# Strictly causal stick-breaking attention, gated convolution and a gated feed-forward block

A Trainium2 kernel in Tile, and a series of changes to it. Each change is traced through the code, then its result is given.

The kernel normalizes 1024 tokens, projects them to queries, keys, values and a gated convolution branch, and then runs attention over eight heads, an output projection and a feed-forward stage. Most products are split into high and low float32r parts, which `mm3` adds up in one PSUM group. In attention, ScalarE writes sigmoid(-z) into `nb` and sigmoid(z) into `wt`, VectorE scans `nb` backwards into running products, and GpSimd multiplies each weight by the product of `nb` over the keys between it and its query. The code up to attention is a list of operations in `Plan`, each with a key, an `after` list and the tokens it takes; a token's index names the PSUM bank, buffer or scratch region it stands for. Tile dependencies, slot releases and the order pinned by `in_order` then fix what each engine waits for.

## The inputs

The reference program's inputs, by name, type and shape:

~~~text
x: float32 [1, 1024, 1024]
norm1_g: float32 [1, 1024]
w_in: float32 [1, 1024, 2560]
q_norm_g: float32 [1, 64]
k_norm_g: float32 [1, 64]
conv_dw_w: float32 [1, 31, 512]
conv_dw_b: float32 [1, 512]
conv_ln_g: float32 [1, 512]
conv_ln_b: float32 [1, 512]
w_out: float32 [1, 1024, 1024]
norm2_g: float32 [1, 1024]
w_up: float32 [1, 1024, 5632]
ffn_dw_w: float32 [1, 3, 2816]
ffn_dw_b: float32 [1, 2816]
w_down: float32 [1, 2816, 1024]
~~~

## The kernel

This version passes the check below. Parts that the changes do not touch are left out, as marked.

~~~python
from contextlib import ExitStack
import concourse.bass as bass
import concourse.tile as tile
from concourse import mybir
from concourse._compat import with_exitstack
from concourse.masks import make_identity
F32 = mybir.dt.float32
F32R = mybir.dt.float32r
BF16 = mybir.dt.bfloat16
AF = mybir.ActivationFunctionType
ALU = mybir.AluOpType
AX = mybir.AxisListType
PSUM = bass.MemoryType.PSUM
P = 128
S = 1024
D = 1024
NT = S // P
ND = D // P
H = 8
DH = 64
CW = 512
KC = 31
DFF = 2816
NF = DFF // P
KF = 3
EPS = 1e-6
BIG = 1e30
FIRST_STAGE = 220.0
LEAD_LOAD, LEAD_W = 17.0, 11.0
LN_AT = 165.0
PAIRS = [1, 2, 2, 2, 2, 2]
AHEAD = 4
ORDERED = (mybir.EngineType.PE, mybir.EngineType.DVE, mybir.EngineType.Activation, mybir.EngineType.Pool)
HORIZON, PATIENCE = 3.0, 200
AHEAD_Z, AHEAD_SCAN = 1.7, 0.9
QK_FROM, QK_TO = -3.0, 7.0
CONV_FROM, CONV_TO = 7.0, 31.0
EARLY = 4.0
W_SHIFT = 0.5
WA_FROM = 30.5
FIRST = 7.0
N_DN = 20
class Plan:
    HAND_OVER, POOL_HAND_OVER = 60, 130
    class Token:
        def __init__(self, name):
            self.name, self.users, self.index, self.turn, self.only = name, [], None, None, None
    class Op:
        __slots__ = ("cost", "emit", "key", "after", "takes", "end", "engine", "n", "kb")
    def __init__(self, slots, in_turn):
        self.in_turn, self.given, self.taken = in_turn, {}, {}
        self.free = {name: [(0.0, i) for i in range(n)] for name, n in slots.items()}
        self.ops, self.tokens = [], []
    def token(self, name, free=False):
        t = Plan.Token(name)
        if name in self.in_turn and not free:
            t.turn = self.given.get(name, 0)
            self.given[name] = t.turn + 1
        self.tokens.append(t)
        return t
# ... lines 61 to 66 left out
    def add(self, cost, *args):
        if not isinstance(cost, dict):
            cost, args = {cost: args[0]}, (lambda eng, f=args[1]: f(),) + args[2:]
        op = Plan.Op()
        op.cost, op.emit, op.key = cost, args[0], args[1]
        op.after = list(args[2]) if len(args) > 2 else []
        op.takes = list(args[3]) if len(args) > 3 else []
        op.end, op.engine, op.n, op.kb = None, None, len(self.ops), 512
        self.ops.append(op)
        return op
# ... lines 77 to 177 left out
):
# ... lines 179 to 187 left out
    def f32(ap):
        return ap.bitcast(F32)
    cst = ctx.enter_context(tc.tile_pool(name="cst", bufs=1))
    ps_ctx = ExitStack()
    ps_ = ps_ctx.enter_context(tc.tile_pool(name="ps", bufs=1, space=PSUM, reuse_waits="tile"))
    def bank(token, shape, name, dt=F32):
        return ps_.tile(shape, dt, tag=f"{token.name}{token.index}", name=name)
    dram = ctx.enter_context(tc.tile_pool(name="dram", bufs=1, space=bass.MemoryType.DRAM))
    x_part = [dram.tile([P, D], F32, tag=f"xp{t}", name=f"x_part{t}") for t in range(NT)]
    conv_d = [dram.tile([P, 2, ND // 2, S // 2], F32, tag=f"conv{n}", name=f"conv_d{n}") for n in range(2)]
    x2_d = [dram.tile([P, D], F32, tag=f"x2{t}", name=f"x2_d{t}") for t in range(NT)]
    act_d = [dram.tile([P, S], F32, tag=f"act{f}", name=f"act_d{f}") for f in range(NF)]
    def const(shape, dt, name):
        return cst.tile(shape, dt, tag=name, name=name)
    const([P, 8], F32, "pad")
    small = ctx.enter_context(tc.tile_pool(name="small", bufs=1))
    mix_ctx = ExitStack()
    mixp = mix_ctx.enter_context(tc.tile_pool(name="mixp", bufs=1, reuse_waits="tile"))
    attn_out = mixp.tile([P, ND // 2, S], F32, tag="attn_out", name="attn_out")
    made = attn_out[:, 1, :P]
    make_identity(nc, made)
    ident_b = const([P, P], BF16, "ident_b")
    nc.vector.tensor_copy(ident_b, made)
    ident_r = const([P, P], F32R, "ident_r")
    nc.vector.tensor_copy(ident_r, made)
    ident = f32(ident_r)
    zero_b = const([P, P], BF16, "zero_b")
    nc.vector.memset(zero_b, 0.0)
    mask_b = const([P, P], BF16, "mask_b")
    nc.gpsimd.affine_select(mask_b, zero_b, pattern=[[-1, P]], base=0, channel_multiplier=1,
                            compare_op=ALU.is_gt, fill=-BIG)
    expo = const([P, 16], F32, "expo")
    nc.vector.memset(expo, -0.5)
    cols_a = const([P, P], F32, "cols_a")
    cols_b = const([P, P], F32, "cols_b")
    NC = CW // P
    sizes = [("q", 1), ("k", 1), ("cb", NC), ("lg", NC), ("lb", NC), ("fb", NF), ("fw", KF * NF)]
    at, n_rows = {}, 0
    for name, size in sizes:
        at[name] = n_rows
        n_rows += size
    qgain = const([P, 1], F32, "qgain")
    def par(name, i):
        return cols_a[:, at[name] + i:at[name] + i + 1]
    def tap(c, j):
        return cols_b[:, j * NC + c:j * NC + c + 1]
    def tap_sum(c, i):
        return sums_b[:, i * NC + c:i * NC + c + 1]
    def rstd(dst, sums, scale):
        nc.gpsimd.tensor_scalar(dst, sums, scale, EPS, op0=ALU.mult, op1=ALU.add)
        nc.gpsimd.tensor_tensor(dst, dst, expo[:, :dst.shape[-1]], op=ALU.pow)
    def split(hi, lo, src, lo_engine=nc.vector):
        nc.scalar.copy(hi, src)
        lo_engine.tensor_tensor(lo, src, f32(hi), op=ALU.subtract)
    def mm3(ps, a_hi, a_lo, b_hi, b_lo, first, last):
        nc.tensor.matmul(ps, a_hi, b_hi, start=first, stop=False)
        nc.tensor.matmul(ps, a_hi, b_lo, start=False, stop=False)
        nc.tensor.matmul(ps, a_lo, b_hi, start=False, stop=last)
    HS = S // 2
    junk = const([P, DH], F32, "junk")
    qkv_ctx = ExitStack()
    qkvp = qkv_ctx.enter_context(tc.tile_pool(name="qkvp", bufs=1, reuse_waits="tile"))
    xs = []
    for tag, n in (("v0", 1), ("k0", 1), ("q0", 1), ("qk1", 2), ("v1", 1)):
        tile_of = qkvp.tile([P, n, 2, D], F32, tag=tag, name=f"x_{tag}")
# ... lines 253 to 255 left out
    convp = conv_ctx.enter_context(tc.tile_pool(name="convp", bufs=1, reuse_waits="tile"))
    hp_ctx, in_ctx = ExitStack(), ExitStack()
    wp = in_ctx.enter_context(tc.tile_pool(name="wp", bufs=1, side="right", reuse_waits="tile"))
    hp0 = in_ctx.enter_context(tc.tile_pool(name="hp0", bufs=1, side="right", reuse_waits="tile"))
    hp = hp_ctx.enter_context(tc.tile_pool(name="hp", bufs=1, side="right", reuse_waits="tile"))
    cp = conv_ctx.enter_context(tc.tile_pool(name="cp", bufs=1, side="right", reuse_waits="tile"))
    n_whl, n_raw_of = [0], [0]
    def whl(shape, dt, name, index=None):
# ... lines 264 to 266 left out
        return wp.tile(shape, dt, tag=f"whl{index}", name=name)
    def raw(shape, dt, name, index=None):
# ... lines 269 to 271 left out
        return wp.tile(shape, dt, tag=f"raw{index}", name=name)
    def wide(token, shape, name, dt=F32):
        if token.index < 2:
            return wp.tile(shape, dt, tag=f"raw{token.index}", name=name)
        return convp.tile(shape, dt, tag=f"co{token.index - 2}", name=name)
    for i in range(2):
        wp.tile([P, D], F32, tag=f"raw{i}", name=f"raw_first{i}")
    for i in range(8):
        wp.tile([P, D], F32, tag=f"whl{i}", name=f"whl_first{i}")
    for i in range(4):
        convp.tile([P, S], F32, tag=f"co{i}", name=f"co_first{i}")
    for i in range(4):
        cp.tile([P, KC - 1 + S], F32, tag=f"pad{i}", name=f"pad_first{i}")
    def squares(token, name):
        return cp.tile([P, 512], F32, tag=f"squares{token.index}", name=name)
    h_hi, h_lo = [], []
    for n in range(2):
        h_hi.append((hp if n else hp0).tile([P, ND, HS], F32R, tag=f"hh{n}", name=f"h_hi{n}"))
        h_lo.append(hp.tile([P, ND, HS], F32R, tag=f"hl{n}", name=f"h_lo{n}"))
# ... lines 291 to 298 left out
    def T(us):
        return (us - FIRST_STAGE) / 8.0
    def part_of(big_tile, i, words):
        return big_tile[:, i * words:(i + 1) * words]
    def in_order(start_at):
        last = {}
        for ins in nc.cur_bb.bb.instructions[start_at:]:
            if ins.engine in ORDERED:
                if ins.engine in last:
                    tc.add_manual_dep(ins, last[ins.engine].name, mybir.DependencyInfo(
# ... lines 309 to 311 left out
    idle = ps_.tile([P, 4, P], F32, tag="s2", name="idle")
# ... lines 313 to 316 left out
    def load_x(t, key):
        op = add("SP", 3500, lambda: nc.sync.dma_start(xs[t // 2][:, t % 2, :], x_t[t]), key)
        return op
    def norm_in(t, x, at_):
        xt = xs[t // 2][:, t % 2, :]
        d, r = {}, plan.token("norm")
        def square():
            d["sq"], d["rs"] = [small.tile([P, 1], F32, tag=f"{tag}{r.index}", name=f"{tag}{t}") for tag in ("sq", "rs")]
            nc.scalar.activation(attn_out[:, 1 + t % 2, :], xt, AF.Square, accum_out=d["sq"])
        a = add("ACT", 1300, square, T(at_), [x], [r])
        b = add("POOL", 1450, lambda: rstd(d["rs"], d["sq"], 1.0 / D), T(at_), [a])
        c = add("DVE", 1290, lambda: nc.vector.scalar_tensor_tensor(xt, xt, d["rs"], g1, op0=ALU.mult, op1=ALU.mult), T(at_), [b])
        r.users += [c]
        h_ready[t] = []
        for i in range(2):
            s = plan.token("s")
            def turn(i=i, s=s):
                d["pt", i] = bank(s, [P, 4, P], f"hT{t}_{i}")
                for k in range(4):
                    nc.tensor.transpose(d["pt", i][:, k, :], xt[:, (4 * i + k) * P:(4 * i + k + 1) * P], ident)
            where = (slice(None), slice(4 * i, 4 * i + 4), slice((t % 4) * P, (t % 4 + 1) * P))
            a = add("PE", 440, turn, T(at_ + 1), [c], [s])
            b = add("ACT", 600, lambda i=i, where=where: nc.scalar.copy(h_hi[t // 4][where], d["pt", i]), T(at_ + 1), [a])
            e = add("DVE", 690, lambda i=i, where=where: nc.vector.tensor_tensor(
                h_lo[t // 4][where], d["pt", i], f32(h_hi[t // 4][where]), op=ALU.subtract), T(at_ + 1), [b])
            s.users += [b, e]
            h_ready[t].append(e)
        norm_done.append(a)
    norm_done = []
    def weights(name, srcs, shape, at_, key=None):
# ... lines 347 to 353 left out
        def high():
            d["hi"], d["lo"] = [whl([P] + shape, F32R, f"{part}_{name}", r.index) for part, r in zip(("hi", "lo"), d["rooms"])]
            nc.scalar.copy(d["hi"], d["raw"])
# ... lines 357 to 362 left out
        return d
    def project_weights(part, blk, at_, keys_=(None, None)):
        col = {"q": 0, "k": 512, "v": 1024}[part] + blk * 256
        return [weights(f"{part}{blk}_{i}", [w_in_k[:, 4 * i:4 * i + 4, col:col + 256]], [4, 256], at_ + i, keys_[i]) for i in range(2)]
    def normalized(name, d, o, m, to, at_):
        r = plan.token("rs8")
        def out_of(eng):
            (nc.scalar.copy if eng == "ACT" else nc.vector.tensor_copy)(to(), d["ps"].rearrange("p t c -> p (t c)") if len(d["ps"].shape) == 3 else d["ps"])
        def square():
            d["sq"], d["rs"] = [small.tile([P, 8], F32, tag=f"{tag}8_{r.index}", name=f"{tag}_{name}") for tag in ("sq", "rs")]
            for i in range(8):
                nc.scalar.activation(junk, to()[:, i * DH:(i + 1) * DH], AF.Square, accum_out=d["sq"][:, i:i + 1])
        def scale():
            for i in range(8):
                group = to()[:, i * DH:(i + 1) * DH]
                nc.scalar.activation(group, group, AF.Copy, scale=d["rs"][:, i:i + 1])
        c = add({"ACT": 600, "DVE": 690}, out_of, T(at_), [m])
        o.users += [c]
        a = add("ACT", 3500, square, T(at_), [c], [r])
        b = add("POOL", 2700, lambda: rstd(d["rs"], d["sq"], 1.0 / DH), T(at_), [a])
        a = add("ACT", 1850, scale, T(at_), [b])
        r.users += [a]
        return a
    def project(part, blk, ws, pairs, ats):
        done.setdefault((part, blk), [])
        for pair, at_ in zip(pairs, ats):
            o, n, d, m = plan.token("o"), pair // 2, {}, None
            for i in range(2):
                t = 2 * pair + i
                tok = slice((t % 4) * P, (t % 4 + 1) * P)
                for kk in range(2):
                    def products(i=i, kk=kk, tok=tok, d=d, o=o, n=n, pair=pair):
                        if (part, blk) not in qkv:
                            qkv[part, blk] = qkvp.tile([P, NT, 256], F32, tag=f"{part}{blk}", name=f"{part}{blk}")
                        if i == kk == 0:
                            d["ps"] = bank(o, [P, 2, 256], f"{part}{blk}_{pair}")
                        w = ws[kk]
                        for k in range(4 * kk, 4 * kk + 4):
                            mm3(d["ps"][:, i, :], h_hi[n][:, k, tok], h_lo[n][:, k, tok], w["hi"][:, k % 4, :], w["lo"][:, k % 4, :],
                                k == 0, k == ND - 1)
                    m = add("PE", 1450, products, T(at_ + 3 * i + 1.5 * kk), [ws[kk]["ready"], h_ready[t][kk]] + ([m] if m else []) + (norm_done if (part, blk) != ("v", 0) else []), [] if m else [o])
                    for r in ws[kk]["rooms"]:
                        r.users += [m]
            if n:
                second_used.append(m)
            def dst(d=d, pair=pair):
                return qkv[part, blk][:, 2 * pair:2 * pair + 2, :]
            if part == "v":
                a = add({"ACT": 590, "DVE": 690}, lambda eng, d=d, dst=dst: (nc.scalar.copy if eng == "ACT" else nc.vector.tensor_copy)(
                    dst(), d["ps"]), T(at_ + 6), [m])
                o.users += [a]
                done[part, blk] += [a]
                continue
            done[part, blk].append(normalized(f"{part}{blk}_{pair}", d, o, m, lambda dst=dst: dst().rearrange("p t c -> p (t c)"), at_ + 6))
    HALF = (KC - 1) // 2
    NE = HALF + HS
    conv_done, co, co_tokens = [], {}, [plan.token("wt", free=True) for c in range(3)]
# ... lines 420 to 422 left out
    z_scratch = {"xsum": 0, "cacc": 2 * NE, "term": 2 * NE + 2 * HS}
    def scratch(token, words):
        at_ = z_scratch[token.name] + token.index * words
        return attn_out.rearrange("p c t -> p (c t)")[:, at_:at_ + words]
    def glu_weights(c, at_, key=None):
        return {part: weights(f"glu_{part}{c}", [w_in_k[:, :, base + c * P:base + (c + 1) * P]], [ND, P], at_ + i, key)
                for i, (part, base) in enumerate((("b", 3 * 512 + CW), ("a", 3 * 512)))}
    def glu(c, ws, ats, conv_at, conv_to):
        nbt, d = plan.token("nb"), {}
        bodies = []
        def clear():
            d["pad"] = cp.tile([P, KC - 1 + S], F32, tag=f"pad{nbt.index}", name=f"cpad{c}").rearrange("p (e t) -> p e t", e=2)
            nc.gpsimd.memset(d["pad"][:, :, :HALF], 0.0)
        first = add("POOL", 150, clear, T(ats[0]), [], [nbt])
        for n, at_ in zip(range(2), ats):
            gate = None
            for j, part in enumerate("ba"):
                o, m = plan.token("o"), None
                e = {}
                for k in range(ND):
                    def products(k=k, part=part, o=o, e=e, n=n):
                        if k == 0:
                            e["ps"] = bank(o, [P, 512], f"glu_{part}{c}_{n}")
# ... lines 446 to 453 left out
                def body(n=n):
                    return d["pad"][:, :, HALF + n * HS // 2:HALF + (n + 1) * HS // 2]
                def apart(e=e):
                    return e["ps"].rearrange("p (t e) -> p e t", e=2)
# ... lines 458 to 464 left out
        def both_sums(eng):
            d["xs"], d["c"] = scratch(xsum, NE), scratch(cacc, HS)
            (nc.gpsimd if eng == "POOL" else nc.vector).tensor_tensor(d["xs"], d["pad"][:, 0, :], d["pad"][:, 1, :], op=ALU.add)
        def key(i, of):
            return T(conv_at + (conv_to - conv_at) * i / of)
# ... lines 470 to 481 left out
        for m in range(HALF):
            def tap_b(m=m):
# ... lines 484 to 487 left out
                else:
                    nc.vector.scalar_tensor_tensor(d["b"], src, tap(c, KC - 2 - 2 * m), d["b"], op0=ALU.mult, op1=ALU.add)
            b = add("DVE", 760, tap_b, key(HALF + 1 + m, 31), [b] if b else [a], [] if b else [zb])
        for m in range(HALF + 1):
            coef = (lambda m=m: tap_sum(c, HALF - 1 - m)) if m < HALF else (lambda: tap(c, 0))
            if m == 0:
                last = add("ACT", 720, lambda coef=coef: nc.scalar.activation(
                    d["c"], d["xs"][:, HALF:HALF + HS], AF.Identity, scale=coef(), bias=sums_b[:, HALF * NC + c:HALF * NC + c + 1]), key(0, 1), [last])
                continue
            tm, e = plan.token("term"), {}
            def times(m=m, tm=tm, e=e, coef=coef):
                e["t"] = scratch(tm, HS)
                nc.scalar.activation(e["t"], d["xs"][:, HALF - m:HALF - m + HS], AF.Copy, scale=coef())
            x = add("ACT", 720, times, key(m * 0.6, 16), [summed], [tm])
            last = add("POOL", 1310, lambda e=e: nc.gpsimd.tensor_tensor(d["c"], d["c"], e["t"], op=ALU.add), key(m * 0.6, 16), [x, last])
            tm.users += [last]
        xsum.users += [x]
        def out_view():
            return co[c].rearrange("p (t e) -> p e t", e=2)
        def shifted():
            co[c] = convp.tile([P, S], F32, tag=f"co{c}", name=f"conv_out{c}")
            nc.scalar.copy(out_view()[:, 0, 0:1], zero_b[:, 0:1])
            nc.scalar.copy(out_view()[:, 0, 1:], d["b"][:, :HS - 1])
        first = add("ACT", 820, shifted, key(1, 1), [b] + co_free, [co_tokens[c]] if c < 3 else [])
        e1 = add("DVE", 760, lambda: nc.vector.tensor_tensor(d["c"], d["c"], d["a"], op=ALU.subtract), key(1, 1), [last, a, b])
        e2 = add("DVE", 760, lambda: nc.vector.tensor_tensor(out_view()[:, 0, :], d["a"], out_view()[:, 0, :], op=ALU.add), key(1, 1), [first, b, e1])
        e3 = add("DVE", 760, lambda: nc.vector.tensor_tensor(out_view()[:, 1, :], d["c"], d["b"], op=ALU.subtract), key(1, 1), [e1, e2])
# ... lines 515 to 522 left out
    def conv_norm(n, at_):
        half = slice(n * HS, (n + 1) * HS)
        d, normed = {}, []
        for t in range(4):
# ... lines 527 to 531 left out
            def stats(t=t, r=r):
                st, d["mv", t], d["rs", t] = [small.tile([P, m], F32, tag=f"{tag}{r.index}", name=f"{tag}{n}_{t}") for tag, m in (("st", 6), ("mv", 2), ("lr", 1))]
# ... lines 534 to 547 left out
        for c in range(4):
# ... lines 549 to 553 left out
            def gate(c=c, r=r):
                d["gate", c] = squares(r, f"gate{n}_{c}")
                nc.scalar.activation(d["gate", c], d["pt", c], AF.Sigmoid, scale=par("lg", c), bias=par("lb", c))
            def dst(c=c):
                return co[c][:, half]
            def parts(c=c):
                return [d[part, c // 2][:, c % 2, :] for part in ("hi", "lo")]
# ... lines 561 to 563 left out
            def high(c=c, parts=parts, dst=dst, two=two):
                if c % 2 == 0:
                    for part, token in zip(("hi", "lo"), two):
                        d[part, c // 2] = cp.tile([P, KC - 1 + S], F32R, tag=f"pad{token.index}", name=f"conv_{part}{n}_{c}")[:, :S].rearrange(
# ... lines 568 to 597 left out
    def params():
        rows = {}
        def load():
            both = convp.tile([P, S], F32, tag="co3", name="param_rows")
            rows["a"], rows["b"] = both[:, :P], both[:, P:2 * P]
            for name, src in (("cb", conv_dw_b), ("lg", conv_ln_g), ("lb", conv_ln_b), ("fb", ffn_dw_b)):
                n = src.shape[1] // P
                nc.sync.dma_start(rows["a"][at[name]:at[name] + n, :], src[0].rearrange("(r p) -> r p", p=P))
            for name, src in (("q", q_norm_g), ("k", k_norm_g)):
                for j in range(2):
                    nc.sync.dma_start(rows["a"][at[name]:at[name] + 1, j * DH:(j + 1) * DH], src)
            nc.sync.dma_start(rows["a"][at["fw"]:at["fw"] + KF * NF, :], ffn_dw_w[0].rearrange("j (f p) -> (j f) p", p=P))
            nc.sync.dma_start(rows["b"][:KC * NC, :], conv_dw_w[0].rearrange("j (c p) -> (j c) p", p=P))
        x = add("SP", 3500, load, T(4.5))
        x.kb = 60
        for which, cols, n in (("a", cols_a, n_rows), ("b", cols_b, KC * NC)):
            s, d = plan.token("s"), {}
            def turn(which=which, n=n, s=s, d=d):
                d["pt"] = bank(s, [P, 512], f"params_{which}")
                nc.tensor.transpose(d["pt"][:, :n], rows[which][:n, :], ident[:n, :n])
            a = add("PE", 120, turn, T(30), [x], [s])
            b = add("DVE", 250, lambda cols=cols, n=n, d=d: nc.vector.tensor_copy(cols[:, :n], d["pt"][:, :n]), T(30), [a])
            s.users += [b]
            params_ready.append(b)
            co_free.append(a)
        def sums():
            taps = cols_b[:, NC:KC * NC].rearrange("p (i e c) -> p i e c", e=2, c=NC)
            nc.vector.tensor_tensor(sums_b[:, :HALF * NC].rearrange("p (i c) -> p i c", c=NC), taps[:, :, 0, :], taps[:, :, 1, :], op=ALU.add)
            bias = cols_a[:, at["cb"]:at["cb"] + NC]
            nc.vector.tensor_tensor(sums_b[:, HALF * NC:(HALF + 1) * NC], bias, bias, op=ALU.add)
            nc.vector.tensor_scalar(qgain, par("q", 0), par("k", 0), DH ** -0.5, op0=ALU.mult, op1=ALU.mult)
        params_ready.append(add("DVE", 250, sums, T(30), list(params_ready)))
    second_used, xl, qk_done = [], {}, {}
    xl[0] = load_x(0, T(-9.9))
    v0 = project_weights("v", 0, 12, (T(-9.8), T(-9.7)))
    for t in range(1, 4):
        xl[t] = load_x(t, T(-9.7 + t / 10))
    glu0 = glu_weights(0, 24, T(-9.3))
    for t in range(4, NT):
        xl[t] = load_x(t, T(-9.3 + t / 10))
    params()
    for t in range(NT):
        norm_in(t, xl[t], (2 + 2 * t) if t < 4 else (10 + 2 * (t - 4)))
    project("v", 0, v0, (0, 1), (12, 18))
    w1 = glu_weights(1, 58)
    ats = {0: ((24, 35), 47, 76), 1: ((58, 69), 76, 105), 2: ((80, 91), 105, 134), 3: ((102, 113), 134, 163)}
    glu(0, glu0, *ats[0])
    project("v", 0, v0, (2, 3), (46, 52))
    glu(1, w1, *ats[1])
    for c in (2, 3):
        glu(c, glu_weights(c, ats[c][0][0]), *ats[c])
    for part, blk, at_, pairs in (("k", 0, 124, (0, 1, 2, 3)), ("q", 0, 147, (0, 1, 2, 3)), ("v", 1, 170, (2, 3, 0, 1))):
        project(part, blk, project_weights(part, blk, at_), pairs, [at_ + 5.8 * i for i in range(4)])
    w_qk = [weights(f"qk_{i}", [w_in_k[:, 2 * i:2 * i + 2, c:c + 256] for c in (256, 768)], [2, 2, 256], 193 + i) for i in range(4)]
    def queries_keys_in(t, at_):
        o, m, d = plan.token("o"), None, {}
        tok = slice((t % 4) * P, (t % 4 + 1) * P)
        for k in range(ND):
            def products(k=k):
                if k == 0:
                    d["ps"] = bank(o, [P, 512], f"qk{t}")
                if "both" not in qkv:
                    qkv["both"] = both = qkvp.tile([P, NT, 512], F32, tag="qk1", name="qk1")
                    qkv["q", 1], qkv["k", 1] = both[:, :, :256], both[:, :, 256:]
                hi, lo = [w_qk[k // 2][part].rearrange("p k b c -> p k (b c)") for part in ("hi", "lo")]
                mm3(d["ps"], h_hi[t // 4][:, k, tok], h_lo[t // 4][:, k, tok], hi[:, k % 2, :], lo[:, k % 2, :], k == 0, k == ND - 1)
            m = add("PE", 685, products, T(at_ + 0.7 * k), [w_qk[k // 2]["ready"]] + ([m] if m else norm_done), [] if m else [o])
            for r in w_qk[k // 2]["rooms"]:
                r.users += [m]
        second_used.append(m)
        def to():
            return qkv["both"][:, t, :]
        qk_done[t] = normalized(f"qk{t}", d, o, m, to, at_ + 6)
    for t in range(4, NT):
        queries_keys_in(t, 193 + 5.5 * (t - 4))
    for n in range(2):
        conv_norm(n, LN_AT + 10 * n)
    def make_one():
        ones_of.append(bank(one_token, [P, 512], "one")[:, :1])
        nc.vector.memset(ones_of[0], 1.0)
    one_token = plan.token("o")
    one_token.only = (2,)
    one_ready = add("DVE", 60, make_one, T(FIRST_STAGE - 14), [], [one_token])
    all_m = []
    def queries_keys(t):
        tok = slice((t % 4) * P, (t % 4 + 1) * P)
        d = {}
        first, share = QK_FROM, (QK_TO - QK_FROM) / 4
        def key(x):
            return first + (t + x) * share
        o, m = plan.token("o"), None
        for k in range(ND):
            def products(k=k):
                if k == 0:
                    d["ps"] = bank(o, [P, 512], f"qk{t}")
                hi, lo = [w_qk[k // 2][part].rearrange("p k b c -> p k (b c)") for part in ("hi", "lo")]
                mm3(d["ps"], h_hi[0][:, k, tok], h_lo[0][:, k, tok], hi[:, k % 2, :], lo[:, k % 2, :], k == 0, k == ND - 1)
            m = add("PE", 685, products, key(k / 8), [w_qk[k // 2]["ready"]] + (second_used if m is None else [m]), [o] if k == 0 else [])
            for r in w_qk[k // 2]["rooms"]:
                r.users += [m]
        all_m.append(m)
        room = plan.token("squares")
        def square():
            d["sq"], d["rs"] = [small.tile([P, 8], F32, tag=f"{tag}8_{room.index}_", name=f"{tag}_qk{t}") for tag in ("sq", "rs")]
            d["squares"] = squares(room, f"squares{t}")
            nc.scalar.activation(d["squares"], d["ps"], AF.Square)
        def scale():
            for n, part in enumerate("qk"):
                nc.vector.tensor_tensor(qkv[part, 1][:, t, :].rearrange("p (h d) -> p h d", d=DH),
                                        d["ps"][:, n * 256:(n + 1) * 256].rearrange("p (h d) -> p h d", d=DH),
                                        d["rs"][:, 4 * n:4 * n + 4].unsqueeze(2).to_broadcast([P, 4, DH]), op=ALU.mult)
        a = add("ACT", 620, square, key(0.5), [m], [room])
        b = add("DVE", 620, lambda: nc.vector.tensor_reduce(d["sq"], d["squares"].rearrange("p (h d) -> p h d", d=DH), axis=AX.X, op=ALU.add),
                key(0.5), [a])
        c = add("POOL", 1900, lambda: rstd(d["rs"], d["sq"], 1.0 / DH), key(0.5), [b])
        e = add("DVE", 750, scale, key(0.5), [c])
        room.users += [b]
        o.users += [a, e]
        qk_done[t] = e
# ... lines 717 to 720 left out
    def late_room():
        if not late:
            late["t"] = qkvp.tile([P, NT, 256], F32, tag="v0", name="late").rearrange("p t c -> p (t c)")
        return late["t"]
    def kept(name):
        if name not in big:
            big[name] = hp.tile([P, 4 * S], F32R, tag={"keys": "hh1", "rest": "hl1"}[name], name=name)
        return big[name]
    def unit(h):
# ... lines 730 to 733 left out
        def staged():
            if h:
                stage["k"] = part_of(kept("keys"), 0, S)
            else:
                nbs[khl.index] = None
                stage["k"] = cp.tile([P, KC - 1 + S], F32R, tag=f"pad{khl.index}", name="first_keys")[:, :S]
            return stage["k"]
        def split_op(part, dst, e, key, after, token):
            d = {}
            def high(eng):
# ... lines 744 to 749 left out
            def low():
                nc.gpsimd.tensor_tensor(d["t"][:, :, 1 - e, :], d["src"], f32(d["t"][:, :, e, :]), op=ALU.subtract)
# ... lines 752 to 775 left out
    for h, half in [(h, half) for h in range(H) for half in range(2)]:
# ... lines 777 to 780 left out
        qd, room, s, d = plan.token("qd"), plan.token("q"), plan.token("s"), {}
        def double(d=d, qd=qd, mine=mine, blk=blk, half=half):
            src = qkv["q", blk][:, 4 * half:4 * half + 4, mine]
            spare = late_room()[:, :S] if blk else attn_out[:, 3, :]
# ... lines 785 to 791 left out
        def q_high(d=d, room=room):
            d["ql"], d["qh"] = part_of(kept("rest"), 4 + room.index, 512), part_of(kept("keys"), 6 + room.index, 512)
            nc.scalar.activation(d["qh"], d["pt"], AF.Identity, scale=qgain)
        def q_low(d=d):
            nc.vector.scalar_tensor_tensor(d["ql"], d["pt"], qgain, f32(d["qh"]), op0=ALU.mult, op1=ALU.subtract)
# ... lines 797 to 804 left out
        q = d
        i = base
        for g in (2 * half, 2 * half + 1):
            ws = []
            for u in range(2):
                tb = 2 * g + u
                w = (tb + 1) * P
                o = S - w
                tq = slice((tb % 4) * P, (tb % 4 + 1) * P)
                nbt, wtt = plan.token("nb"), plan.token("wt")
                d = {}
                ones, twos = [one_ready], []
                for n in range((w + 511) // 512):
                    cs, ce = n * 512, min(w, (n + 1) * 512)
                    m = max(ce - cs, 256)
                    z = plan.token("z")
                    def score(d=d, n=n, cs=cs, ce=ce, m=m, tb=tb, tq=tq, w=w, h=h, q=q, kst=kst, z=z):
                        zt = d["z", n] = bank(z, [P, 512], f"z{h}_{tb}_{n}")
                        ks = part_of(big["keys"], 1 + kst.index, S)
                        nc.tensor.matmul(zt[:, :m], q["qh"][:, tq], ks[:, cs:cs + m], start=True, stop=False)
                        if tb // 4 == n:
                            nc.tensor.matmul(zt[:, tb * P - cs:w - cs], ident_b, mask_b, start=False, stop=False)
                        nc.tensor.matmul(zt[:, :m], q["ql"][:, tq], ks[:, cs:cs + m], start=False, stop=True)
                    def below(d=d, n=n, cs=cs, ce=ce, o=o, nbt=nbt, wtt=wtt, tb=tb, h=h):
                        if n == 0:
                            if nbs[nbt.index] is None:
                                nbs[nbt.index] = cp.tile([P, KC - 1 + S], F32, tag=f"pad{nbt.index}", name=f"nb{h}_{tb}")
                                nc.gpsimd.memset(nbs[nbt.index][:, S:S + 1], 1.0)
                            d["nb"] = nbs[nbt.index]
                            d["wt"] = wide(wtt, [P, S], f"wt{h}_{tb}")
                        nc.scalar.activation(d["nb"][:, o + cs:o + ce], d["z", n][:, :ce - cs], AF.Sigmoid, scale=-1.0)
                    def above(d=d, n=n, cs=cs, ce=ce):
                        nc.scalar.activation(d["wt"][:, cs:ce], d["z", n][:, :ce - cs], AF.Sigmoid)
                    k = i - AHEAD_Z + 0.3 * u
                    a = add("PE", 2 * (m / 2.4 + 10) + 40, score, k, [q_ready] + k_ready, [z])
                    b = add("ACT", 160 + 0.86 * (ce - cs), below, k, [a] + twos[-1:], [] if n else [nbt, wtt])
                    c = add("ACT", 160 + 0.86 * (ce - cs), above, k, [b])
                    z.users += [b, c]
                    kst.users += [a]
                    room.users += [a]
                    ones.append(b)
                    twos.append(c)
                def scan(d=d, o=o, w=w):
                    nb, one = d["nb"], ones_of[0]
                    rev = nb[:, S - 1:o - 1:-1] if o else nb[:, S - 1::-1]
                    nc.vector.tensor_tensor_scan(rev, rev, one.to_broadcast([P, w]), 1.0, op0=ALU.mult, op1=ALU.bypass)
                def times(d=d, o=o, w=w):
                    nc.gpsimd.tensor_tensor(d["wt"][:, :w], d["wt"][:, :w], d["nb"][:, o + 1:S + 1], op=ALU.mult)
                a = add("DVE", 130 + 2.1 * w, scan, i - AHEAD_SCAN + 0.3 * u, ones)
                b = add("POOL", 310 + 1.5 * w, times, i - AHEAD_SCAN + 0.3 * u, [a] + twos)
                nbt.users += [b]
                ws.append((b, d, wtt))
            last = None
            if g % 2 == 0:
                po, pd = plan.token("o"), {}
            for sp in range(g + 1):
# ... lines 861 to 876 left out
                def low(d=d, h=h, g=g, sp=sp, tl=tl):
                    if "tl" not in big:
                        big["tl"] = convp.tile([P, 2, 2, 256], F32R, tag="co3", name="tl")
                    d["tl"] = big["tl"][:, tl.index]
                    nc.vector.tensor_tensor(d["tl"], d["pt"], f32(d["th"]), op=ALU.subtract)
                def products(d=d, g=g, sp=sp, pd=pd, vst=vst):
                    for j in range(2):
                        sb = 2 * sp + j
# ... lines 885 to 901 left out
            if g % 2:
                pa, pb = slice(e * DH, (e + 1) * DH), slice((1 - e) * DH, (2 - e) * DH)
                dst = attn_out[pa, h // 2, half * 512:(half + 1) * 512]
                def copied(dst=dst, pd=pd, pb=pb):
                    nc.scalar.copy(dst, pd["po"].rearrange("p a t -> p (a t)")[pb, :])
                def summed(dst=dst, pd=pd, pa=pa):
                    nc.vector.tensor_tensor(dst, pd["po"].rearrange("p a t -> p (a t)")[pa, :], dst, op=ALU.add)
                a = add("ACT", 580, copied, i + 0.3, [last, prev_last] + conv_normed)
# ... lines 910 to 917 left out
    def w_out_rows(k):
        room = plan.token("whl")
        def load():
            if not wd:
                for part, pool in (("hh0", hp0), ("hl0", hp)):
                    wd[part] = pool.tile([P, 4 * S], F32R, tag=part, name=f"w_{part}")
# ... lines 924 to 931 left out
    def conv_half(n, k0, k1):
        def key(x):
            return k0 + (k1 - k0) * x
        for t in range(4 * n, 4 * n + 4):
            d, xr, mr = {}, plan.token("whl"), plan.token("whl")
            tok = slice((t % 4) * P, (t % 4 + 1) * P)
            def load_x(t=t, d=d, xr=xr):
                d["x"] = whl([P, D], F32, f"xt{t}", xr.index)
                nc.sync.dma_start(d["x"], x_t[t])
# ... lines 941 to 944 left out
            def k(x, t=t):
                return key(0.25 * (t % 4 + x))
# ... lines 947 to 950 left out
            for nn in range(2):
                o, r, m = plan.token("o"), plan.token("squares"), None
                cols = slice(nn * 512, (nn + 1) * 512)
                for kk in range(4):
                    def products(nn=nn, kk=kk, t=t, d=d, cols=cols, o=o):
                        if kk == 0:
                            d["ps", nn] = bank(o, [P, 512], f"op{t}_{nn}")
# ... lines 958 to 960 left out
                def out_of(nn=nn, t=t, d=d, r=r):
                    d["prod", nn] = squares(r, f"prod{t}_{nn}")
                    nc.scalar.copy(d["prod", nn], d["ps", nn])
                def summed(nn=nn, d=d, cols=cols):
                    nc.gpsimd.tensor_tensor(d["x"][:, cols], d["prod", nn], d["x"][:, cols], op=ALU.add)
                c = add("ACT", 600, out_of, k(nn / 2 + 0.5), [m], [r])
# ... lines 967 to 977 left out
    def pair_tile(room, name):
        return qkvp.tile([P, 2, D], F32R, tag=("k0", "q0")[room.index], name=name)
# ... lines 980 to 982 left out
        def load():
            d["raw"] = f32(pair_tile(room, f"rawo{k}"))[:, 0, :]
            nc.sync.dma_start(d["raw"], w_out[k * P:(k + 1) * P, :])
        def high():
            w_attn[k] = [whl([P, D], F32R, f"{part}o{k}", r.index) for part, r in zip(("hi", "lo"), rooms)]
            nc.scalar.copy(w_attn[k][0], d["raw"])
# ... lines 989 to 993 left out
    def new_block(names, pool, tag):
        t = pool.tile([P, 2 * len(names), 4, HS], F32R, tag=tag, name=f"b{names[0]}")
# ... lines 996 to 1004 left out
    psz, pso = [ps_ctx.enter_context(tc.tile_pool(name=f"ps_{n}", bufs=b, space=PSUM, reuse_waits="tile"))
# ... lines 1006 to 1008 left out
    ffn = ffn_ctx.enter_context(tc.tile_pool(name="ffn", bufs=1, side="right", reuse_waits="tile"))
# ... lines 1010 to 1014 left out
    op = op_ctx.enter_context(tc.tile_pool(name="op", bufs=1, reuse_waits="tile"))
# ... lines 1016 to 1019 left out
    def gain_row():
        g2.append(op.tile([P, D], F32, tag="h2", name="g2_row", bufs=2))
        nc.sync.dma_start(g2[0], norm2_g[0].rearrange("(o d) -> o d", o=1).to_broadcast([P, D]))
    def gain_copy(i):
        g2.append(psz.tile([P, 512], F32, tag="z", name=f"g2_{i}"))
        nc.vector.tensor_copy(g2[1 + i], g2[0][:, i * 512:(i + 1) * 512])
# ... lines 1026 to 1031 left out
    def tokens(t, key):
# ... lines 1033 to 1037 left out
        def load():
            d["x"] = op.tile([P, D], F32, tag="xt", name=f"x2_{t}", bufs=3)
            nc.sync.dma_start(d["x"], x_part[t])
        def m_high():
            d["m"] = (op.tile([P, 2, 4, P], F32R, tag="m", name=f"m{t}", bufs=1) if mr.index else
# ... lines 1043 to 1049 left out
        for nn in range(2):
            o = plan.token("o")
            cols = slice(nn * 512, (nn + 1) * 512)
            def products(nn=nn, cols=cols):
                d["ps", nn] = pso.tile([P, 512], F32, tag="bank", name=f"opa{t}_{nn}")
# ... lines 1055 to 1064 left out
        def square():
            d["sq"], d["rs"] = [small.tile([P, 1], F32, tag=f"{tag}{r.index}", name=f"{tag}2_{t}") for tag in ("sq", "rs")]
            d["h"] = op.tile([P, D], F32, tag="h2", name=f"h2_{t}", bufs=2)
            nc.scalar.activation(d["h"], d["x"], AF.Square, accum_out=d["sq"])
# ... lines 1069 to 1071 left out
        for nn in range(2):
# ... lines 1073 to 1078 left out
            def turn(nn=nn):
                d["b", nn] = psz.tile([P, 4, P], F32, tag="z", name=f"h2T{t}_{nn}")
# ... lines 1081 to 1096 left out
        if t < NT // 2:
            vr, copies = plan.token("v"), []
            def straight(eng, nn):
                if nn == 0:
                    raws[t] = op.tile([P, 2, 4, P], F32, tag="v", name=f"raws{t}", bufs=2)
# ... lines 1102 to 1110 left out
        def third():
            d["t2"], d["t3"] = [op.tile([P, 4, P], F32, tag=f"t{k}", name=f"t{k}_{t}") for k in "12"]
# ... lines 1113 to 1127 left out
    def load_up(f):
        both = []
        for b in (0, DFF):
            both.append(op.tile([P, ND, P], F32, tag="xt", name=f"rawu{f}_{b}", bufs=3) if f % 2 else
# ... lines 1132 to 1134 left out
    def sums_up(f, raws):
        A = {}
        def both(name, src):
            if name in ("11", "22"):
                tag, bufs = {"11": ("v", 2), "22": ("m", 1)}[name]
                t = op.tile([P, 2, 4, P], F32R, tag=tag, name=f"a{name}_{f}", bufs=bufs)
# ... lines 1141 to 1145 left out
        s1 = op.tile([P, 4, P], F32, tag=f"t{f % 2 + 1}", name=f"s1_{f}")
# ... lines 1147 to 1161 left out
    A = {}
    def first_operands(key):
        d = {}
        def load(n):
            d[n] = (op.tile([P, ND, P], F32, tag="xt", name="rawu0_1", bufs=3) if n else
# ... lines 1167 to 1177 left out
        def both(name, of, after, k):
            def high():
                t = (op.tile([P, 2, 4, P], F32R, tag="m", name=f"a{name}_0", bufs=1) if name == "22" else
# ... lines 1181 to 1184 left out
            return [a, add({"DVE": 700, "POOL": 1330}, lambda eng: (nc.vector if eng == "DVE" else nc.gpsimd).tensor_tensor(
                A[name][1], src(of), f32(A[name][0]), op=ALU.subtract), key + k, [a])]
        def total(dst, x, y, op_, after, k):
            def emit(eng):
                if dst == "s1":
# ... lines 1190 to 1206 left out
    def up(f, A):
        def product(a, b):
            ps = (pso.tile([P, 512], F32, tag="bank", name=f"u{f}_{a}") if a in ("11", "12") else
                  psz.tile([P, 512], F32, tag="z", name=f"u{f}_{a}"))
# ... lines 1211 to 1216 left out
        y = op.tile([P, S], F32, tag="h2", name=f"y{f}", bufs=2)
# ... lines 1218 to 1234 left out
    gv = mixp.tile([P, 4, S], F32, tag="attn_out", name="gv")
    for f in range(NF):
# ... lines 1237 to 1239 left out
        if f + 1 < NF:
            A = sums_up(f + 1, raw_next)
# ... lines 1242 to 1244 left out
    def load_raw(src):
# ... lines 1246 to 1248 left out
        t = place[0].tile([P, D], F32, tag=place[1], name=name, bufs=place[2]) if place else raw([P, D], F32, name)
# ... lines 1250 to 1252 left out
    def load_pair(p):
        return [load_raw(src) for f in (2 * p, 2 * p + 1) for src in (act_d[f], w_down[f * P:(f + 1) * P, :])]
    def operand(src, lo_engine=nc.vector):
        nonlocal n_slot
        t = (whl([P, 2, HS], F32R, f"wd{n_slot}") if n_slot % (8 + N_DN) < 8 else
             dn.tile([P, 2, HS], F32R, tag="w", name=f"wd{n_slot}", bufs=N_DN))
        n_slot += 1
        whole = src
        if lo_engine is nc.vector:
            whole = pso.tile([P, HS], F32, tag="bank", name=f"whole{n_slot}")
# ... lines 1263 to 1307 left out
    sums = hp0.tile([P, 4, D], F32, tag="hh0", name="c_1")
# ... lines 1309 to 1314 left out
    dn = up_ctx.enter_context(tc.tile_pool(name="dn", bufs=1, side="right", reuse_waits="tile"))
    def quarters(tiles):
        return [t[:, k * HS:(k + 1) * HS] for t in tiles for k in range(2)]
    sums["12"] = quarters([op.tile([P, D], F32, tag="h2", name=f"c12_{k}", bufs=2) for k in range(2)])
    sums["22"] = quarters([gv[:, k, :] for k in (0, 2)])
    def block(src, name, s):
        t = s + 4 * (name[0] == "2")
        return src[t][:, HS:] if name[1] == "2" else src[t][:, :HS]
# ... lines 1323 to 1326 left out
    for i in range(len(PAIRS)):
        for n, name in enumerate(using):
# ... lines 1329 to 1334 left out
            for s in range(4):
                tok = slice(s * P, (s + 1) * P)
                if begins:
                    banks[which, s] = psz.tile([P, HS], F32, tag="z", name=f"dn{i}_{name}_{s}")
# ... lines 1339 to 1354 left out
_INS = ['x', 'norm1_g', 'w_in', 'q_norm_g', 'k_norm_g', 'conv_dw_w', 'conv_dw_b', 'conv_ln_g', 'conv_ln_b',
        'w_out', 'norm2_g', 'w_up', 'ffn_dw_w', 'ffn_dw_b', 'w_down']
_OUTS = [((1, 1024, 1024), 'float32')]
def kernel(**inputs):
# ... lines 1359 to 1365 left out
    for name in _INS:
        a = _np.ascontiguousarray(inputs[name])
        arrays[f"in_{name}_dram"] = a
        args.append(nc.dram_tensor(f"in_{name}_dram", a.shape, _mybir.dt.from_np(a.dtype), kind="ExternalInput").ap())
    for i, (shape, dtype) in enumerate(_OUTS):
        dt = _mybir.dt.from_np(_np.dtype(dtype))
        args.append(nc.dram_tensor(f"out_{i}_dram", shape, dt, kind="ExternalOutput").ap())
# ... lines 1373 to 1378 left out
~~~

## The check

Each version is built for the chip and then run in the instruction-level simulator with its race detector on. The run must end, and the outputs must be finite and agree with the reference within bounds. A version can fail by a data race (a PSUM bank conflict among them), a semaphore race, a deadlock, NaN or inf, wrong values, a read of memory that it has not written, or a refusal by the build. The simulator fills memory that was never written with NaN and refuses most reads of bytes that still belong to an earlier tile. Tile gives a tile its slot at its first write; tiles of one tag take their slots in the order in which the code first writes them, while other ready work may be reordered; a deadlock over slots is found when the kernel is built.

## Change 1, to the kernel above

This one passes the check and is taken as given; a later change starts from it.

~~~diff
--- before.py
+++ after.py
@@ -24,10 +24,9 @@
 NF = DFF // P
 KF = 3
 EPS = 1e-6
-BIG = 1e30
 FIRST_STAGE = 220.0
 LEAD_LOAD, LEAD_W = 17.0, 11.0
-LN_AT = 165.0
+LN_AT = 195.0
 PAIRS = [1, 2, 2, 2, 2, 2]
 AHEAD = 4
 ORDERED = (mybir.EngineType.PE, mybir.EngineType.DVE, mybir.EngineType.Activation, mybir.EngineType.Pool)
@@ -213,9 +212,6 @@
     ident = f32(ident_r)
     zero_b = const([P, P], BF16, "zero_b")
     nc.vector.memset(zero_b, 0.0)
-    mask_b = const([P, P], BF16, "mask_b")
-    nc.gpsimd.affine_select(mask_b, zero_b, pattern=[[-1, P]], base=0, channel_multiplier=1,
-                            compare_op=ALU.is_gt, fill=-BIG)
     expo = const([P, 16], F32, "expo")
     nc.vector.memset(expo, -0.5)
     cols_a = const([P, P], F32, "cols_a")
@@ -498,8 +494,8 @@
             def times(m=m, tm=tm, e=e, coef=coef):
                 e["t"] = scratch(tm, HS)
                 nc.scalar.activation(e["t"], d["xs"][:, HALF - m:HALF - m + HS], AF.Copy, scale=coef())
-            x = add("ACT", 720, times, key(m * 0.6, 16), [summed], [tm])
-            last = add("POOL", 1310, lambda e=e: nc.gpsimd.tensor_tensor(d["c"], d["c"], e["t"], op=ALU.add), key(m * 0.6, 16), [x, last])
+            x = add("ACT", 720, times, key(m, 16), [summed], [tm])
+            last = add("POOL", 1310, lambda e=e: nc.gpsimd.tensor_tensor(d["c"], d["c"], e["t"], op=ALU.add), key(m, 16), [x, last])
             tm.users += [last]
         xsum.users += [x]
         def out_view():
@@ -637,10 +633,10 @@
         xl[t] = load_x(t, T(-9.3 + t / 10))
     params()
     for t in range(NT):
-        norm_in(t, xl[t], (2 + 2 * t) if t < 4 else (10 + 2 * (t - 4)))
+        norm_in(t, xl[t], (2 + 2 * t) if t < 4 else (8 + 3 * t))
     project("v", 0, v0, (0, 1), (12, 18))
     w1 = glu_weights(1, 58)
-    ats = {0: ((24, 35), 47, 76), 1: ((58, 69), 76, 105), 2: ((80, 91), 105, 134), 3: ((102, 113), 134, 163)}
+    ats = {0: ((24, 35), 47, 80), 1: ((58, 69), 80, 113), 2: ((80, 91), 113, 146), 3: ((102, 113), 146, 179)}
     glu(0, glu0, *ats[0])
     project("v", 0, v0, (2, 3), (46, 52))
     glu(1, w1, *ats[1])
@@ -673,11 +669,15 @@
     for n in range(2):
         conv_norm(n, LN_AT + 10 * n)
     def make_one():
-        ones_of.append(bank(one_token, [P, 512], "one")[:, :1])
-        nc.vector.memset(ones_of[0], 1.0)
+        words = bank(one_token, [P, S // 2], "one")
+        nc.vector.memset(words, 0.0)
+        ones_of.append(words.bitcast(BF16))
+    def make_diagonal():
+        nc.tensor.transpose(ones_of[0][:, :P], ident_b, ident_b[:, ::-1])
     one_token = plan.token("o")
     one_token.only = (2,)
-    one_ready = add("DVE", 60, make_one, T(FIRST_STAGE - 14), [], [one_token])
+    one_ready = add("DVE", 900, make_one, T(FIRST_STAGE - 14), [], [one_token])
+    one_ready = add("PE", 60, make_diagonal, T(FIRST_STAGE - 14), [one_ready])
     all_m = []
     def queries_keys(t):
         tok = slice((t % 4) * P, (t % 4 + 1) * P)
@@ -692,7 +692,7 @@
                     d["ps"] = bank(o, [P, 512], f"qk{t}")
                 hi, lo = [w_qk[k // 2][part].rearrange("p k b c -> p k (b c)") for part in ("hi", "lo")]
                 mm3(d["ps"], h_hi[0][:, k, tok], h_lo[0][:, k, tok], hi[:, k % 2, :], lo[:, k % 2, :], k == 0, k == ND - 1)
-            m = add("PE", 685, products, key(k / 8), [w_qk[k // 2]["ready"]] + (second_used if m is None else [m]), [o] if k == 0 else [])
+            m = add("PE", 685, products, key(k / 8), [w_qk[k // 2]["ready"]] + ([] if m is None else [m]), [o] if k == 0 else [])
             for r in w_qk[k // 2]["rooms"]:
                 r.users += [m]
         all_m.append(m)
@@ -814,22 +814,20 @@
                 nbt, wtt = plan.token("nb"), plan.token("wt")
                 d = {}
                 ones, twos = [one_ready], []
-                for n in range((w + 511) // 512):
-                    cs, ce = n * 512, min(w, (n + 1) * 512)
+                middle = [] if w <= 512 else [384] if w == 640 else [512]
+                for n, (cs, ce) in enumerate(zip([0] + middle, middle + [w])):
                     m = max(ce - cs, 256)
                     z = plan.token("z")
                     def score(d=d, n=n, cs=cs, ce=ce, m=m, tb=tb, tq=tq, w=w, h=h, q=q, kst=kst, z=z):
                         zt = d["z", n] = bank(z, [P, 512], f"z{h}_{tb}_{n}")
                         ks = part_of(big["keys"], 1 + kst.index, S)
                         nc.tensor.matmul(zt[:, :m], q["qh"][:, tq], ks[:, cs:cs + m], start=True, stop=False)
-                        if tb // 4 == n:
-                            nc.tensor.matmul(zt[:, tb * P - cs:w - cs], ident_b, mask_b, start=False, stop=False)
                         nc.tensor.matmul(zt[:, :m], q["ql"][:, tq], ks[:, cs:cs + m], start=False, stop=True)
                     def below(d=d, n=n, cs=cs, ce=ce, o=o, nbt=nbt, wtt=wtt, tb=tb, h=h):
                         if n == 0:
                             if nbs[nbt.index] is None:
                                 nbs[nbt.index] = cp.tile([P, KC - 1 + S], F32, tag=f"pad{nbt.index}", name=f"nb{h}_{tb}")
-                                nc.gpsimd.memset(nbs[nbt.index][:, S:S + 1], 1.0)
+                                nc.gpsimd.memset(nbs[nbt.index][:, S:S + 1], 0.0)
                             d["nb"] = nbs[nbt.index]
                             d["wt"] = wide(wtt, [P, S], f"wt{h}_{tb}")
                         nc.scalar.activation(d["nb"][:, o + cs:o + ce], d["z", n][:, :ce - cs], AF.Sigmoid, scale=-1.0)
@@ -845,9 +843,9 @@
                     ones.append(b)
                     twos.append(c)
                 def scan(d=d, o=o, w=w):
-                    nb, one = d["nb"], ones_of[0]
+                    nb = d["nb"]
                     rev = nb[:, S - 1:o - 1:-1] if o else nb[:, S - 1::-1]
-                    nc.vector.tensor_tensor_scan(rev, rev, one.to_broadcast([P, w]), 1.0, op0=ALU.mult, op1=ALU.bypass)
+                    nc.vector.tensor_tensor_scan(rev, rev, ones_of[0][:, :w], 0.0, op0=ALU.mult, op1=ALU.add)
                 def times(d=d, o=o, w=w):
                     nc.gpsimd.tensor_tensor(d["wt"][:, :w], d["wt"][:, :w], d["nb"][:, o + 1:S + 1], op=ALU.mult)
                 a = add("DVE", 130 + 2.1 * w, scan, i - AHEAD_SCAN + 0.3 * u, ones)
~~~

## Change 2, to the kernel above

~~~diff
--- before.py
+++ after.py
@@ -822,8 +822,6 @@
                         zt = d["z", n] = bank(z, [P, 512], f"z{h}_{tb}_{n}")
                         ks = part_of(big["keys"], 1 + kst.index, S)
                         nc.tensor.matmul(zt[:, :m], q["qh"][:, tq], ks[:, cs:cs + m], start=True, stop=False)
-                        if tb // 4 == n:
-                            nc.tensor.matmul(zt[:, tb * P - cs:w - cs], ident_b, mask_b, start=False, stop=False)
                         nc.tensor.matmul(zt[:, :m], q["ql"][:, tq], ks[:, cs:cs + m], start=False, stop=True)
                     def below(d=d, n=n, cs=cs, ce=ce, o=o, nbt=nbt, wtt=wtt, tb=tb, h=h):
                         if n == 0:
~~~

The change removes the matmul that adds `mask_b` to the diagonal block of the scores, leaving the `qh` and `ql` products. Two things are to be checked: whether columns on and above the diagonal still get zero weight in `wt` and factor one in the `nb` scan, and whether the two remaining matmuls form a complete accumulation group over `zt[:, :m]`.

`mask_b` holds 0 where p - j > 0 and -1e30 elsewhere. Its matmul was the only term of `score` that told keys on or above the diagonal from keys below it. Without it, `below` stores sigmoid(-z) and `above` stores sigmoid(z) of an ordinary finite score for those keys, not 1 and 0. `scan` starts at 1.0 at column `S - 1` and multiplies downwards with `op1=ALU.bypass`, so row p of the diagonal block takes in 128 - p factors below one before it reaches key p - 1. `times` then leaves positive weight on keys p to 127. In the first block, row 0 must have no weight at all and receives 128 weights.

The remaining group is whole: the `qh` product has `start=True`, the `ql` product has `stop=True`, and both cover `zt[:, :m]`. The scores are therefore complete but unmasked. Every row of every diagonal block, in all eight heads, attends to itself, rows 0 to 126 also attend to later tokens, and any true weights are scaled down, so the output has wrong values.

Verdict: it gives wrong values.

Result: the version gave wrong values.

~~~text
output 0 (1, 1024, 1024): relative error 5.625e-01 (under 2e-2 is asked for); farthest at (0, 110, 594): 34.404083251953125 for -19.532329559326172
~~~

## Change 3, on top of change 1

~~~diff
--- before.py
+++ after.py
@@ -814,8 +814,8 @@
                 nbt, wtt = plan.token("nb"), plan.token("wt")
                 d = {}
                 ones, twos = [one_ready], []
-                middle = [] if w <= 512 else [384] if w == 640 else [512]
-                for n, (cs, ce) in enumerate(zip([0] + middle, middle + [w])):
+                for n in range((w + 511) // 512):
+                    cs, ce = n * 512, min(w, (n + 1) * 512)
                     m = max(ce - cs, 256)
                     z = plan.token("z")
                     def score(d=d, n=n, cs=cs, ce=ce, m=m, tb=tb, tq=tq, w=w, h=h, q=q, kst=kst, z=z):
~~~

The change splits the score columns at multiples of 512 again, so a width of 640 becomes blocks of 512 and 128 instead of 384 and 256. Two things are to be checked: whether the 256 key columns read from `ks` for the 128-wide block are written by then, and whether the blocks fill every `nb` and `wt` column that `scan` and `times` read.

For w = 640 (tb = 4) the loop gives blocks (0, 512) and (512, 640). The second has m = max(128, 256) = 256, so its matmuls read `ks[:, 512:768]` of a part that is `S` = 1024 columns wide. Every score of one head and half is added with the same list, `[q_ready] + k_ready`. In this half, tb = 7 has w = 1024 and reads up to column 1023 behind that list alone, so the list stands for all 1024 columns, 512 to 767 among them. The surplus columns 128 to 255 of `zt` go nowhere, because `below` and `above` read `:ce - cs`, 128 columns.

With o = 384, `below` fills `nb` columns 384 to 895 and then 896 to 1023, and `above` fills `wt` columns 0 to 511 and 512 to 639. `scan` reads 1023 down to 384 after all three entries of `ones`: `one_ready` and the two `below` operations. `times` reads `nb` 385 to 1024, the last being the column set to 0.0, and `wt` 0 to 639 after both entries of `twos`. No column is missing, and the other widths split at the same places under either loop.

Verdict: it passes the check.

Result: the version passed the check.

## Change 4, to the kernel above

~~~diff
--- before.py
+++ after.py
@@ -822,14 +822,12 @@
                         zt = d["z", n] = bank(z, [P, 512], f"z{h}_{tb}_{n}")
                         ks = part_of(big["keys"], 1 + kst.index, S)
                         nc.tensor.matmul(zt[:, :m], q["qh"][:, tq], ks[:, cs:cs + m], start=True, stop=False)
-                        if tb // 4 == n:
-                            nc.tensor.matmul(zt[:, tb * P - cs:w - cs], ident_b, mask_b, start=False, stop=False)
                         nc.tensor.matmul(zt[:, :m], q["ql"][:, tq], ks[:, cs:cs + m], start=False, stop=True)
                     def below(d=d, n=n, cs=cs, ce=ce, o=o, nbt=nbt, wtt=wtt, tb=tb, h=h):
                         if n == 0:
                             if nbs[nbt.index] is None:
                                 nbs[nbt.index] = cp.tile([P, KC - 1 + S], F32, tag=f"pad{nbt.index}", name=f"nb{h}_{tb}")
-                                nc.gpsimd.memset(nbs[nbt.index][:, S:S + 1], 1.0)
+                                nc.gpsimd.memset(nbs[nbt.index][:, S:S + 1], 0.0)
                             d["nb"] = nbs[nbt.index]
                             d["wt"] = wide(wtt, [P, S], f"wt{h}_{tb}")
                         nc.scalar.activation(d["nb"][:, o + cs:o + ce], d["z", n][:, :ce - cs], AF.Sigmoid, scale=-1.0)
~~~

The change removes the matmul that adds `mask_b` to the scores and sets column `S` of the `nb` tiles to 0.0 instead of 1.0. Two things are to be checked: whether `scan`, starting from 1.0, excludes the columns on and above the diagonal from each row's product, and whether `times` gives those columns zero weight in `wt`.

`scan` runs from column `S - 1` down to o, with initial value 1.0 and `op1=ALU.bypass`, so its state is a plain product of every `nb` entry it has passed. With the mask matmul gone, the entries on and above the diagonal are sigmoid(-z) of finite scores, all below one. Row p thus carries 128 - p extra factors by the time it reaches key p - 1. Nothing in the scan resets the state at the diagonal.

`times` multiplies the weight of key j by `nb` of key j + 1. Column `S` is the partner of key w - 1 alone, so 0.0 there clears one column of the diagonal block. Of its 128 × 129 / 2 = 8256 cells on or above the diagonal, 128 become zero and 8128 keep sigmoid(z) times a positive product. Even row 127, whose own weight is now zero, has every earlier weight scaled by sigmoid(-z) of its diagonal score. In all heads and blocks tokens attend to themselves and to later tokens, so the output has wrong values.

Verdict: it gives wrong values.

Result: the version gave wrong values.

~~~text
output 0 (1, 1024, 1024): relative error 4.955e-01 (under 2e-2 is asked for); farthest at (0, 110, 594): 27.865459442138672 for -19.532329559326172
~~~
